# Normed layer: forgetting attention, stick-breaking attention, window pooling, gated output projection

A Trainium2 kernel in Tile, and a series of changes to it. Each change is traced through the code, then its result is given.

The kernel runs five phases over 128-row blocks: two groups of forgetting attention (`Fox`), a stick-breaking attention (`Stick`), a window pooling (`Pool`) and a gated output projection (`Out`). Matmul operands are split into FP16 high and low parts, and `projections` is one generator whose steps `advance` mixes with the `qk` and `pv` work of earlier units. `opening` handles the first block from F32 weights kept in `held` and `heldf`, then `load` turns them into FP16 slots. `negc` carries the cumulated forget terms; it shares the single `aux` slot of pool `big` with `held`, and `spread` fills it block by block by DMA. Tile supplies the semaphores and slots, while `manual_schedule` fixes the code order of the tensor engine throughout and of all engines in the opening.

## The inputs

The reference program's inputs, by name, type and shape:

~~~text
x: float32 [1, 2048, 1024]
norm_g: float32 [1, 1024]
w_in: float32 [1, 1024, 3592]
b_f: float32 [1, 8]
q_norm_g: float32 [1, 64]
k_norm_g: float32 [1, 64]
w_pool: float32 [1, 4, 64, 64]
pool_scale: float32 [1, 256]
w_out: float32 [1, 1024, 1024]
~~~

## The kernel

This version passes the check below.

~~~python
import math
from contextlib import ExitStack
import concourse.bass as bass
import concourse.tile as tile
from concourse import mybir
from concourse._compat import with_exitstack
from concourse.masks import make_identity
F32 = mybir.dt.float32
F16 = mybir.dt.float16
BF16 = mybir.dt.bfloat16
AF = mybir.ActivationFunctionType
ALU = mybir.AluOpType
AX = mybir.AxisListType
PSUM = bass.MemoryType.PSUM
DRAM = bass.MemoryType.DRAM
P = 128
KT = 8
D = 1024
HD = 64
NH = 4
EPS = 1e-6
HS = 1024.0
WS = 32768.0
QS = 4096.0
PS = 16384.0
BS = 1024.0
NEG = -2.0 ** 120
LB = 5
LEAD = 10
DEPTH = 3
TB = 5
PB = 5
FHIA = "sv"
FHIB = "v"
FLO = "gg"
SHI = "sv"
SLO = "gg"
SA = "v"
LX = 3
PAT = [9, 9, 10, 10, 11, 11, 12, 12, 13, 13, 14, 14, 15, 15, 15, 15]
XTRA = 32
LEAD0 = 8
LEADS = {}
VB = 5
GB = 1
XD = 8
HQ = "yyyyyyyy"
HF = 3
LAH = (1, 1, 1, 1, 1)
XB = 2
HPX = (0, 0, 0, 0, 0)
QB4 = "y"
QW = "y"
QPARK = "s"
QLX = "s"
QGAT = "s"
QCD = "g"
QSPR = "s"
QMIX = "y"
QOL = "s"
QOR = "s"
QOUT = "y"
PN = 4
MN = 2
ML = 1
OA = 1
IA = (1,)
IB = (0, 15)
IS = (0, 15)
IO = (0,)
M1 = 2
M2 = 1
M3 = 3
M4 = 1
HOOK = 3
X1 = 1
X0 = 2
PBK = 5
CU0 = 3
RO0 = 6
LTA = (16, 16, 20)
LTB = (16, 16, 20)
LTS = (10, 10, 10)
KB = 5
QB = 1
QNB = 1
QTB = 3
WINDOWS = (2, 4, 8, 16)
@with_exitstack
def hybrid(ctx: ExitStack, tc, xN, w_in, w_out, ng, b_f, qg, kg, w_pool, p_scale, bands, out):
    nc = tc.nc
    v, s, g, t, sy = nc.vector, nc.scalar, nc.gpsimd, nc.tensor, nc.sync
    S = xN.shape[0]
    NT = S // P
    CH = min(1024, S)
    const = ctx.enter_context(tc.tile_pool(name="const", bufs=1))
    wpl = ctx.enter_context(tc.tile_pool(name="wpl", bufs=KT))
    big = ctx.enter_context(tc.tile_pool(name="big", bufs=1))
    xp = ctx.enter_context(tc.tile_pool(name="xp", bufs=2))
    at = ctx.enter_context(tc.tile_pool(name="at", bufs=2))
    sm = ctx.enter_context(tc.tile_pool(name="sm", bufs=3))
    pj = ctx.enter_context(tc.tile_pool(name="pj", bufs=3, space=PSUM))
    ps = ctx.enter_context(tc.tile_pool(name="ps", bufs=2, space=PSUM))
    po = ctx.enter_context(tc.tile_pool(name="po", bufs=1, space=PSUM))
    def pick(pattern, k):
        return {"v": v, "g": g, "s": s}[pattern[k % len(pattern)]]
    def dq(k):
        return {"y": sy, "s": s, "g": g}[k]
    dr = ctx.enter_context(tc.tile_pool(name="dr", bufs=1, space=DRAM))
    mix = [dr.tile([P, D], F32, name=f"mix{j}", tag=f"mix{j}") for j in range(NT)]
    gat = [dr.tile([P, D], F32, name=f"gat{j}", tag=f"gat{j}") for j in range(NT)]
    xTd = [dr.tile([P, 2, KT, P], F16, name=f"xTd{j}", tag=f"xTd{j}") for j in range(NT)]
    cd = [dr.tile([8, P], F32, name=f"cd{j}", tag=f"cd{j}") for j in range(NT)]
    s.preload_act_table_set("natural_log_exp_and_others")
    ident = const.tile([P, P], F32, name="ident")
    make_identity(nc, ident)
    ones = const.tile([P, P], F32, name="ones")
    g.memset(ones, 1.0)
    tri = const.tile([P, P], F32, name="tri")
    g.affine_select(tri, ones, [[-1, P]], ALU.is_ge, 0.0, base=0, channel_multiplier=1)
    id16 = const.tile([P, P], BF16, name="id16")
    g.tensor_copy(id16, ident)
    zero = at.tile([P, P], BF16, name="zero", tag="oa")
    g.memset(zero, 0.0)
    cmask = const.tile([P, P], BF16, name="cmask")
    g.affine_select(cmask, zero, [[1, P]], ALU.is_ge, NEG, base=0, channel_multiplier=-1)
    ngt = const.tile([P, KT], F32, name="ngt")
    bft = const.tile([P, 8], F32, name="bft")
    qgt = const.tile([P, HD], F32, name="qgt")
    kgt = const.tile([P, HD], F32, name="kgt")
    gain = const.tile([P, HD], F32, name="gain")
    gmax = const.tile([P, 1], F32, name="gmax")
    ginv = const.tile([P, 1], F32, name="ginv")
    c1 = const.tile([P, 1], F32, name="c1")
    c1i = const.tile([P, 1], F32, name="c1i")
    def gains():
        v.tensor_tensor(gain, qgt, kgt, ALU.mult)
        v.tensor_reduce(gmax, gain, AX.X, ALU.max, apply_absolute_value=True)
        v.tensor_scalar(gmax, gmax, 1e-20, None, ALU.max, ALU.bypass)
        v.reciprocal(ginv, gmax)
        v.tensor_scalar(gain, gain, ginv[:, 0:1], None, ALU.mult, ALU.bypass)
        v.tensor_scalar(c1, gmax, 1.0 / (8.0 * QS * QS), None, ALU.mult, ALU.bypass)
        v.reciprocal(c1i, c1)
    tiny = const.tile([P, 1], F32, name="tiny")
    g.memset(tiny, 1e-30)
    nsum = const.tile([P, 8], F32, name="nsum")
    g.memset(nsum, 0.0)
    def rsqrt(y, a, n, tag):
        l_ = sm.tile([P, n], F32, name=f"l_{tag}", tag=f"rs{n}")
        s.activation(l_, a, AF.Ln)
        s.activation(y, l_, AF.Exp, scale=-0.5)
        q_ = sm.tile([P, n], F32, name=f"q_{tag}", tag=f"rs{n}")
        v.tensor_tensor(q_, y, y, ALU.mult)
        v.tensor_tensor(q_, q_, a, ALU.mult)
        v.tensor_scalar(q_, q_, -0.5, 1.5, ALU.mult, ALU.add)
        v.tensor_tensor(y, y, q_, ALU.mult)
    class Weights:
        def __init__(self, name, src, c0, widths, gains):
            self.name, self.src, self.c0, self.widths, self.gains = name, src, c0, widths, gains
            self.n = sum(widths)
            self.fa = const.tile([P, KT * len(widths)], F32, name=f"fa{name}")
            self.nf = KT * len(widths)
        def raw(self, kt, a, what):
            c = self.c0 + sum(self.widths[:a])
            wr = xp.tile([P, self.widths[a]], F32, name=f"{what}{self.name}_{kt}_{a}", tag="raw", bufs=LX)
            dq(QW).dma_start(wr, self.src[kt * P:(kt + 1) * P, c:c + self.widths[a]])
            return wr
        def measure(self, kt):
            for a, n in enumerate(self.widths):
                wr = self.raw(kt, a, "wm")
                junk = at.tile([P, n], BF16, name=f"jk{self.name}_{kt}_{a}", tag="pp", bufs=PB)
                acc = self.fa[:, a * KT + kt:a * KT + kt + 1]
                s.activation(junk, wr, AF.Square, scale=ngt[:, kt:kt + 1] if self.gains else 1.0, accum_out=acc)
        def scale(self):
            nm = self.name
            fs = sm.tile([P, 2], F32, name=f"fs{nm}", tag="fs", bufs=1)
            g.memset(fs, 0.0)
            v.tensor_reduce(fs[:, 0:1], self.fa[:, 0:self.nf], AX.X, ALU.add)
            pb = ps.tile([P, 1024], F32, name=f"pb{nm}", tag="sp")
            t.matmul(pb[:, 0:2], ones, fs, start=True, stop=True)
            sw = const.tile([P, 1], F32, name=f"sw{nm}")
            s.activation(sw, pb[:, 0:1], AF.Ln, bias=tiny[:, 0:1])
            s.activation(sw, sw, AF.Exp, scale=-0.5)
            v.tensor_scalar(sw, sw, WS, None, ALU.mult, ALU.bypass)
            iw = const.tile([P, 1], F32, name=f"iw{nm}")
            v.reciprocal(iw, sw)
            ks = const.tile([P, KT], F32, name=f"ks{nm}")
            if self.gains:
                v.tensor_scalar(iw, iw, 1.0 / HS, None, ALU.mult, ALU.bypass)
                v.tensor_scalar(ks, ngt, sw[:, 0:1], None, ALU.mult, ALU.bypass)
            else:
                v.tensor_copy(ks, sw.broadcast_to([P, KT]))
            self.ks, self.iw, self.sw = ks, iw, sw
        def load(self, into):
            self.w = []
            for kt in range(KT):
                row = []
                for a, n in enumerate(self.widths):
                    wr = self.raw(kt, a, "wr")
                    wt = into(kt, a)
                    sc = self.ks[:, kt:kt + 1]
                    s.activation(wt[:, 0, :], wr, AF.Copy, scale=sc)
                    v.scalar_tensor_tensor(wt[:, 1, :], wr, sc, wt[:, 0, :], ALU.mult, ALU.subtract)
                    row.append(wt)
                self.w.append(row)
                yield kt
        def slots(self, kt, a):
            if a:
                return const.tile([P, 2, self.widths[a]], F16, name=f"w{self.name}_{kt}_{a}")
            return wpl.tile([P, 2, self.widths[a]], F16, name=f"w{self.name}_{kt}", tag="w")
        def fetch(self, kt):
            n = self.widths[0]
            if kt == 0:
                self.held = big.tile([P, KT, n], F32, name="held", tag="aux")
                self.heldf = at.tile([P, KT, self.widths[1]], F32, name="heldf", tag="qn", bufs=QNB)
                s.dma_start(self.heldf, self.src[:, self.c0 + n:self.c0 + self.n].rearrange("(k p) c -> p k c", p=P))
                self.raw = lambda kt, a, what: self.heldf[:, kt] if a else self.held[:, kt]
            sy.dma_start(self.held[:, kt], self.src[kt * P:(kt + 1) * P, self.c0:self.c0 + n])
        def weigh(self, kt, eng):
            held = self.held[:, kt]
            junk = at.tile([P, self.widths[0]], BF16, name=f"jh_{kt}", tag="pp", bufs=PB)
            acc = self.fa[:, kt:kt + 1]
            if eng is s:
                s.activation(junk, held, AF.Square, scale=ngt[:, kt:kt + 1], accum_out=acc)
            else:
                v.tensor_tensor_reduce(junk, held, held, self.g2[:, kt:kt + 1], 0.0, ALU.mult, ALU.add, acc)
        def weigh_few(self):
            self.g2 = sm.tile([P, KT], F32, name="g2", tag="g2", bufs=1)
            v.tensor_tensor(self.g2, ngt, ngt, ALU.mult)
            jf = sm.tile([P, KT, 8], F32, name="jf", tag="jf", bufs=1)
            v.tensor_tensor(jf, self.heldf, ngt.unsqueeze(2).broadcast_to([P, KT, 8]), ALU.mult)
            v.tensor_tensor(jf, jf, jf, ALU.mult)
            v.tensor_reduce(self.fa[:, KT:KT + 1], jf, AX.XY, ALU.add)
    def project(psum, x, w, a, c0, n):
        for kt in range(KT):
            wt = w.w[kt][a]
            for i, (xa, wa) in enumerate(((0, 0), (0, 1), (1, 0))):
                t.matmul(psum, x[:, xa, kt, :], wt[:, wa, c0:c0 + n], start=(kt == 0 and i == 0), stop=(kt == KT - 1 and i == 2))
            yield
    def together(gens, extra=None):
        for kt in range(KT):
            if extra:
                next(extra)
            for gen in gens:
                next(gen)
                yield
    def pairs16(hi, lo, src, scale):
        s.activation(hi, src, AF.Copy, scale=scale)
        v.scalar_tensor_tensor(lo, src, scale, hi, ALU.mult, ALU.subtract)
    def rows_of(j):
        xn = xp.tile([P, D], F32, name=f"xn{j}", tag="raw", bufs=LX)
        sy.dma_start(xn, xN[j * P:(j + 1) * P, :])
        return xn
    def squares(j, xn):
        junk = at.tile([P, D], BF16, name=f"xj{j}", tag="pp", bufs=PB)
        ssq = sm.tile([P, 1], F32, name=f"ssq{j}", tag="ssq")
        s.activation(junk, xn, AF.Square, accum_out=ssq)
        return ssq
    def unit_of(j, ssq):
        v.tensor_scalar(ssq, ssq, 1.0 / D, EPS, ALU.mult, ALU.add)
        r = sm.tile([P, 1], F32, name=f"r{j}", tag="r")
        rsqrt(r, ssq, 1, f"x{j}")
        v.tensor_scalar(r, r, HS, None, ALU.mult, ALU.bypass)
        return r
    def make_x(j, rows=None):
        if rows is None:
            xn = rows_of(j)
            rows = xn, unit_of(j, squares(j, xn))
        xn, r = rows
        return transpose_rows(xn, r, f"x{j}", j)
    def transpose_rows(src, scale, tag, park=None):
        pp = at.tile([P, 2 * D], F16, name=f"pp{tag}", tag="pp", bufs=PB)
        pairs16(pp[:, 0:D], pp[:, D:2 * D], src, scale[:, 0:1])
        x = xp.tile([P, 2, KT, P], F16, name=f"xT{tag}", tag="xT", bufs=XB)
        sy.dma_start_transpose(x.rearrange("p a k t -> p (a k) t"), pp)
        if park is not None:
            keep_x(park, x)
        return x
    def keep_x(j, x):
        dq(QPARK).dma_start(xTd[j], x)
    def load_x(j, ph):
        x = xp.tile([P, 2, KT, P], F16, name=f"xT{ph}{j}", tag="xT", bufs=XB)
        dq(QLX).dma_start(x, xTd[j])
        return x
    def chunks(base):
        c0 = base
        while c0 < S:
            e = min(S, (c0 // CH + 1) * CH)
            yield c0, e
            c0 = e
    def scores(h, qT, Kc, c0, c1_, tag, mask):
        sp = ps.tile([P, 1024], F32, name=f"sp{tag}", tag="sp")
        off = c0 % CH
        b = c0
        while b < c1_:
            e = min(c1_, (b // 512 + 1) * 512)
            m_ = mask and b == c0
            for a in range(2):
                t.matmul(sp[:, b - c0 + off:e - c0 + off], qT[:, a * NH + h, :], Kc[b // 512][:, h, b % 512:b % 512 + e - b], start=(a == 0), stop=(a == 1 and not m_))
            if m_:
                t.matmul(sp[:, off:off + P], id16, cmask, start=False, stop=True)
            b = e
        return sp[:, off:off + c1_ - c0]
    def split_t(p32, n, tag, hi_eng, lo_eng):
        pp = at.tile([P, 2 * CH], F16, name=f"pp{tag}", tag="pp", bufs=PB)
        hi, lo = pp[:, 0:n], pp[:, n:2 * n]
        if hi_eng is s:
            s.copy(hi, p32)
        else:
            hi_eng.tensor_copy(hi, p32)
        lo_eng.tensor_tensor(lo, p32, hi, ALU.subtract)
        tt = at.tile([P, 2 * CH // P, P], F16, name=f"tt{tag}", tag="tt", bufs=TB)
        sy.dma_start_transpose(tt[:, :2 * n // P, :], pp[:, :2 * n])
        return tt
    def pv(o, h, parts, Vc):
        first = True
        for n_, (c0, c1_, tt) in enumerate(parts):
            nb = (c1_ - c0) // P
            for b in range(nb):
                jj = c0 // P + b
                vt = Vc[jj // 4][:, jj % 4, h, :]
                last = n_ == len(parts) - 1 and b == nb - 1
                t.matmul(o[:, 0:P], tt[:, b, :], vt, start=first, stop=False)
                t.matmul(o[:, 0:HD], tt[:, nb + b, :], vt[:, 0:HD], start=False, stop=last)
                first = False
    def heads(ap):
        return ap.rearrange("p (h d) -> p h d", h=NH)
    def stacks(tag, j, qsrc, ksrc, sc, Kc):
        qs = at.tile([P, 2, NH, P], F16, name=f"qs{tag}", tag="qs", bufs=QB)
        ks = at.tile([P, NH, P], F16, name=f"ks{tag}", tag="ks")
        qh, ql = qs[:, 0, :, 0:HD], qs[:, 0, :, HD:P]
        pairs16(ks[:, :, 0:HD], ks[:, :, HD:P], heads(ksrc), sc)
        pairs16(qh, ql, heads(qsrc), sc)
        v.tensor_copy(qs[:, 1, :, HD:P], qh)
        v.tensor_copy(qs[:, 1, :, 0:HD], ql)
        qT = at.tile([P, 2 * NH, P], F16, name=f"qT{tag}", tag="qT", bufs=QTB)
        if j % 4 == 3:
            Kc[j // 4] = big.tile([P, NH, 512], F16, name=f"K{tag}", tag="K", bufs=KB)
        o_ = (j % 4) * P
        sy.dma_start_transpose(Kc[j // 4][:, :, o_:o_ + P], ks.rearrange("p h d -> p (h d)"))
        sy.dma_start_transpose(qT, qs.rearrange("p a h d -> p (a h d)"))
        return qT
    def values(ph, i, j, Vc, src):
        if i % 4 == 0:
            Vc[j // 4] = big.tile([P, 4, NH, P], F16, name=f"V{ph}_{i}", tag="V", bufs=VB)
        vt = Vc[j // 4][:, j % 4, :, :]
        pairs16(vt[:, :, 0:HD], vt[:, :, HD:P], heads(src), 1.0 / WS)
    ring = [0]
    def keep_gate(ph, i, j, src, iw, c):
        if ph == "p" or ph == "s" and i > 2:
            gt = phases[3].spare(2 + ring[0] % 5)
            ring[0] += 1
        else:
            gt = at.tile([P, 256], F32, name=f"gt{ph}_{i}", tag="gt", bufs=GB)
        s.activation(gt, src, AF.Copy, scale=iw[:, 0:1])
        dq(QGAT).dma_start(gat[j][:, c:c + 256], gt)
    class Fox:
        def __init__(self, ph, w, cols):
            self.ph, self.w, self.cols = ph, w, cols
            self.first = ph == "a"
            self.col = 0 if self.first else 256
            self.Vc = {}
            self.ctx = {}
            self.late = None
        def start(self):
            ph = self.ph
            self.Kc = {}
            self.negc = big.tile([P, NH, S], F32, name=f"negc{ph}", tag="aux")
            iw = self.w.iw
            self.i2 = const.tile([P, 1], F32, name=f"i2{ph}")
            v.tensor_scalar(self.i2, iw, iw[:, 0:1], 1.0 / HD, ALU.mult, ALU.mult)
            self.iq = const.tile([P, 1], F32, name=f"iq{ph}")
            v.tensor_scalar(self.iq, iw, QS, None, ALU.mult, ALU.bypass)
            self.iv = const.tile([P, 1], F32, name=f"iv{ph}")
            v.tensor_scalar(self.iv, iw, WS, None, ALU.mult, ALU.bypass)
        def x(self, i):
            j = NT - 1 - i
            return make_x(j) if self.first else load_x(j, self.ph)
        def forget(self, i, j, x, cff):
            pf = pj.tile([P, 512], F32, name=f"pf{i}", tag="pj")
            for _ in project(pf[:, 0:8], x, self.w, 1, cff, 8):
                pass
            return pf, self.logs(i, pf)
        def logs(self, i, pf, scale=None):
            u = sm.tile([P, 8], F32, name=f"u{i}", tag="u")
            v.scalar_tensor_tensor(u, pf[:, 0:8], (self.w.iw if scale is None else scale)[:, 0:1], bft, ALU.mult, ALU.add)
            e = sm.tile([P, 8], F32, name=f"e{i}", tag="e")
            s.activation(e, u, AF.Abs)
            s.activation(e, e, AF.Exp, scale=-1.0)
            w1 = sm.tile([P, 8], F32, name=f"w1{i}", tag="w1")
            v.tensor_scalar(w1, e, 1.0, None, ALU.add, ALU.bypass)
            lw = sm.tile([P, 8], F32, name=f"lw{i}", tag="lw")
            s.activation(lw, w1, AF.Ln)
            v.scalar_tensor_tensor(w1, w1, 1.0, e, ALU.subtract, ALU.subtract)
            v.tensor_tensor(lw, lw, w1, ALU.subtract)
            v.tensor_scalar(u, u, -1.0, 0.0, ALU.mult, ALU.max)
            nl = sm.tile([P, 8], F32, name=f"nl{i}", tag="nl")
            v.tensor_tensor(nl, lw, u, ALU.add)
            v.tensor_scalar(nl, nl, c1i[:, 0:1], None, ALU.mult, ALU.bypass)
            return nl
        def cumulate(self, i, j, pf, nl):
            t.matmul(pf[:, 64:72], tri, nl, start=True, stop=False)
            t.matmul(pf[:, 64:72], ones, nsum, start=False, stop=True)
            v.tensor_tensor(nsum, nsum, nl, ALU.add)
            cn = sm.tile([P, 8], F32, name=f"cn{i}", tag="cn")
            v.tensor_copy(cn, pf[:, 64:72])
            return pf, cn
        def rows(self, i, j, pf, cn):
            t.transpose(pf[0:8, 128:256], cn, ident)
            cr = sm.tile([8, P], F32, name=f"cr{i}", tag="cr")
            v.tensor_copy(cr, pf[0:8, 128:256])
            dq(QCD).dma_start(cd[j], cr)
        def begin(self, xn):
            self.pf0 = po.tile([P, 512], F32, name="pf0", tag="o")
            self.both = ps.tile([P, 1024], F32, name="pqkv0", tag="sp")
            xt = ps.tile([P, 1024], F32, name="xt0", tag="sp")
            for kt in range(KT):
                t.transpose(xt[:, kt * P:(kt + 1) * P], xn[:, kt * P:(kt + 1) * P], ident)
            self.xg = at.tile([P, KT, P], F32, name="xg0", tag="tt", bufs=TB)
            v.tensor_tensor(self.xg, xt.rearrange("p (k b) -> p k b", k=KT), ngt.unsqueeze(2).broadcast_to([P, KT, P]), ALU.mult)
        def direct(self, kt):
            w = self.w
            edge = dict(start=kt == 0, stop=kt == KT - 1)
            t.matmul(self.pf0[:, 0:8], self.xg[:, kt], w.heldf[:, kt], **edge)
            for c in (0, 512):
                t.matmul(self.both[:, c:c + 512], self.xg[:, kt], w.held[:, kt, c:c + 512], **edge)
        def rescale(self, r):
            rr = sm.tile([P, 1], F32, name="r0", tag="r0", bufs=1)
            v.tensor_scalar(rr, r, 1.0 / HS, None, ALU.mult, ALU.bypass)
            f0 = sm.tile([P, 1], F32, name="f0", tag="f0", bufs=1)
            v.tensor_scalar(f0, r, self.w.sw[:, 0:1], None, ALU.mult, ALU.bypass)
            self.qkv0 = at.tile([P, 1024], F32, name="qkv0", tag="L", bufs=LB)
            s.activation(self.qkv0[:, 0:512], self.both[:, 0:512], AF.Copy, scale=f0[:, 0:1])
            s.activation(self.qkv0[:, 512:1024], self.both[:, 512:1024], AF.Copy, scale=f0[:, 0:1])
            self.late = (self.pf0, self.logs(0, self.pf0, rr), 0)
        def opened(self):
            j = NT - 1
            pqk, pvg = self.qkv0[:, 0:512], self.qkv0[:, 512:1024]
            self.ctx[0] = self.normed(0, j, pqk)
            values(self.ph, 0, j, self.Vc, pvg[:, 0:256])
            keep_gate(self.ph, 0, j, pvg[:, 256:512], self.w.iw, 0)
        def belated(self, n):
            if self.late and n == CU0:
                pf, nl, i = self.late
                self.pfc = self.cumulate(i, NT - 1 - i, pf, nl)
            elif self.late and n == RO0:
                i = self.late[2]
                self.rows(i, NT - 1 - i, *self.pfc)
                self.spread(NT - 1 - i)
                self.late = None
        def spread(self, j):
            h0 = 0 if self.first else NH
            blk = slice(j * P, (j + 1) * P)
            dq(QSPR).dma_start(self.negc[:, :, blk], cd[j][h0:h0 + NH, :].partition_broadcast(P))
        def proj(self, i, x):
            ph, w = self.ph, self.w
            j = NT - 1 - i
            cq, cv, cff = self.cols
            h0 = 0 if self.first else NH
            if self.first and i == 0:
                for _ in range(16):
                    yield
                return
            pqk = pj.tile([P, 512], F32, name=f"pqk{ph}_{i}", tag="pj")
            if i in (IA if self.first else IB):
                pvg = pj.tile([P, 512], F32, name=f"pvg{ph}_{i}", tag="pj")
                extra = None
                if cff is not None:
                    pf = pj.tile([P, 512], F32, name=f"pf{i}", tag="pj")
                    extra = project(pf[:, 0:8], x, w, 1, cff, 8)
                n = 0
                for _ in together([project(pqk, x, w, 0, cq, 512), project(pvg, x, w, 0, cv, 512)], extra):
                    n += 1
                    self.belated(n)
                    yield
                if cff is not None:
                    nl = self.logs(i, pf)
                    self.late = (pf, nl, i)
                self.ctx[i] = self.normed(i, j, pqk)
                if cff is None:
                    self.spread(j)
                values(ph, i, j, self.Vc, pvg[:, 0:256])
                keep_gate(ph, i, j, pvg[:, 256:512], w.iw, h0 * HD)
                return
            if cff is not None:
                pf, nl = self.forget(i, j, x, cff)
            n = 0
            for _ in project(pqk, x, w, 0, cq, 512):
                n += 1
                self.belated(n)
                yield
            if cff is not None:
                pf, cn = self.cumulate(i, j, pf, nl)
            qT = self.normed(i, j, pqk)
            pvg = pj.tile([P, 512], F32, name=f"pvg{ph}_{i}", tag="pj")
            n = 0
            for _ in project(pvg, x, w, 0, cv, 512):
                n += 1
                if n == 3 and cff is not None:
                    self.rows(i, j, pf, cn)
                yield
            self.spread(j)
            values(ph, i, j, self.Vc, pvg[:, 0:256])
            keep_gate(ph, i, j, pvg[:, 256:512], w.iw, h0 * HD)
            self.ctx[i] = qT
        def normed(self, i, j, pqk):
            ph = self.ph
            qn = at.tile([P, 512], F32, name=f"qn{ph}_{i}", tag="qn", bufs=QNB)
            s.activation(qn, pqk, AF.Square)
            ss = sm.tile([P, 8], F32, name=f"ss{ph}_{i}", tag="ss")
            v.tensor_reduce(ss, qn.rearrange("p (h d) -> p h d", d=HD), AX.X, ALU.add)
            v.tensor_scalar(ss, ss, self.i2[:, 0:1], EPS, ALU.mult, ALU.add)
            f = sm.tile([P, 8], F32, name=f"f{ph}_{i}", tag="f")
            rsqrt(f, ss, 8, f"qk{ph}_{i}")
            v.tensor_scalar(f, f, self.iq[:, 0:1], None, ALU.mult, ALU.bypass)
            v.tensor_tensor(qn.rearrange("p (h d) -> p h d", d=HD), pqk.rearrange("p (h d) -> p h d", d=HD),
                            f.unsqueeze(2).broadcast_to([P, 2 * NH, HD]), ALU.mult)
            g.tensor_tensor(heads(qn[:, 256:512]), heads(qn[:, 256:512]), gain.unsqueeze(1).broadcast_to([P, NH, HD]), ALU.mult)
            return stacks(f"{ph}_{i}", j, qn[:, 0:256], qn[:, 256:512], 1.0, self.Kc)
        def qk(self, i, h):
            ph, negc = self.ph, self.negc
            j = NT - 1 - i
            qT = self.ctx[i]
            cs = list(chunks(j * P))
            n_ = len(cs)
            mm = sm.tile([P, 2], F32, name=f"mm{ph}_{i}_{h}", tag="mm")
            ls = []
            for a, (c0, c1_) in enumerate(cs):
                tag = f"{ph}_{i}_{h}_{a}"
                sp = scores(h, qT, self.Kc, c0, c1_, tag, a == 0)
                lt = at.tile([P, CH], F32, name=f"L{tag}", tag="L", bufs=LB)
                lt = lt[:, :c1_ - c0]
                v.tensor_tensor_reduce(lt, sp, negc[:, h, c0:c1_], c1[:, 0:1], 4 * NEG if a == 0 else mm[:, a - 1:a],
                                       ALU.add, ALU.max, mm[:, a:a + 1])
                ls.append(lt)
            nm = sm.tile([P, 1], F32, name=f"nm{ph}_{i}_{h}", tag="nm")
            v.tensor_scalar(nm, mm[:, n_ - 1:n_], -1.0, math.log(PS), ALU.mult, ALU.add)
            la = sm.tile([P, 2], F32, name=f"la{ph}_{i}_{h}", tag="la")
            parts = []
            for a, (c0, c1_) in enumerate(cs):
                s.activation(ls[a], ls[a], AF.Exp, bias=nm[:, 0:1], accum_out=la[:, a:a + 1])
                tt = split_t(ls[a], c1_ - c0, f"{ph}_{i}_{h}_{a}", pick(FHIA if ph == "a" else FHIB, h + a), pick(FLO, h + a))
                parts.append((c0, c1_, tt))
            if n_ == 2:
                v.tensor_tensor(la[:, 0:1], la[:, 0:1], la[:, 1:2], ALU.add)
            rl = sm.tile([P, 1], F32, name=f"rl{ph}_{i}_{h}", tag="rl", bufs=6)
            v.reciprocal(rl, la[:, 0:1])
            v.tensor_tensor(rl, rl, self.iv, ALU.mult)
            return parts, rl
        def pv(self, i, h, parts, rl):
            j = NT - 1 - i
            if h == 0:
                self.om = at.tile([P, 256], F32, name=f"om{self.ph}_{i}", tag="om")
            self.finish(self.om, h, parts, rl, f"{self.ph}_{i}_{h}")
            if h == NH - 1:
                c = self.col
                dq(QMIX).dma_start(mix[j][:, c:c + 256], self.om)
        def finish(self, om, h, parts, scale, tag):
            o = po.tile([P, 512], F32, name=f"o{tag}", tag="o")
            pv(o, h, parts, self.Vc)
            oa = at.tile([P, HD], F32, name=f"oa{tag}", tag="oa")
            s.activation(oa, o[:, 0:HD], AF.Copy, scale=scale[:, 0:1])
            v.scalar_tensor_tensor(om[:, h * HD:(h + 1) * HD], o[:, HD:P], scale[:, 0:1], oa, ALU.mult, ALU.add)
    class Stick(Fox):
        def __init__(self, w):
            self.ph, self.w = "s", w
            self.Vc, self.ctx, self.late = {}, {}, None
            self.first = False
            self.col = 768
        def start(self):
            iw = self.w.iw
            self.Kc = {}
            self.c2 = const.tile([P, 1], F32, name="c2")
            v.tensor_scalar(self.c2, iw, iw[:, 0:1], WS * WS / 8.0, ALU.mult, ALU.mult)
            self.nc2 = const.tile([P, 1], F32, name="nc2")
            v.tensor_scalar(self.nc2, self.c2, -1.0, None, ALU.mult, ALU.bypass)
            self.io = const.tile([P, 1], F32, name="io")
            v.tensor_scalar(self.io, iw, WS / PS, None, ALU.mult, ALU.bypass)
        def proj(self, i, x):
            w = self.w
            j = NT - 1 - i
            pqk = pj.tile([P, 512], F32, name=f"pqks_{i}", tag="pj")
            if i in IS:
                pvg = pj.tile([P, 512], F32, name=f"pvgs_{i}", tag="pj")
                yield from together([project(pqk, x, w, 0, 0, 512), project(pvg, x, w, 0, 512, 512)])
            else:
                yield from project(pqk, x, w, 0, 0, 512)
            qT = stacks(f"s_{i}", j, pqk[:, 0:256], pqk[:, 256:512], 1.0 / WS, self.Kc)
            if i not in IS:
                pvg = pj.tile([P, 512], F32, name=f"pvgs_{i}", tag="pj")
                yield from project(pvg, x, w, 0, 512, 512)
            values("s", i, j, self.Vc, pvg[:, 0:256])
            keep_gate("s", i, j, pvg[:, 256:512], w.iw, 768)
            self.ctx[i] = qT
        def qk(self, i, h):
            j = NT - 1 - i
            qT = self.ctx[i]
            parts = []
            rprev = None
            for a, (c0, c1_) in enumerate(chunks(j * P)):
                tag = f"s_{i}_{h}_{a}"
                n = c1_ - c0
                sp = scores(h, qT, self.Kc, c0, c1_, tag, False)
                beta = at.tile([P, CH], F32, name=f"be{tag}", tag="L", bufs=LB)
                s.activation(beta[:, :n], sp, AF.Sigmoid, scale=self.c2[:, 0:1])
                rr = at.tile([P, CH + 1], F32, name=f"rr{tag}", tag="L", bufs=LB)
                gg = rr[:, 1:n + 1]
                s.activation(gg, sp, AF.Sigmoid, scale=self.nc2[:, 0:1])
                if a == 0:
                    g.affine_select(beta[:, 0:P], beta[:, 0:P], [[1, P]], ALU.is_gt, 0.0, base=0, channel_multiplier=-1)
                    g.affine_select(gg[:, 0:P], gg[:, 0:P], [[1, P]], ALU.is_gt, 1.0, base=0, channel_multiplier=-1)
                if rprev is None:
                    g.memset(rr[:, 0:1], PS)
                    init = PS
                else:
                    g.tensor_copy(rr[:, 0:1], rprev)
                    init = rprev
                v.tensor_tensor_scan(gg, gg, gg, init, ALU.mult, ALU.bypass)
                rprev = rr[:, n:n + 1]
                pick(SA, h + a).tensor_tensor(beta[:, :n], beta[:, :n], rr[:, 0:n], ALU.mult)
                tt = split_t(beta[:, :n], n, tag, pick(SHI, h + a), pick(SLO, h + a))
                parts.append((c0, c1_, tt))
            return parts, self.io
    class Pool:
        ph = "p"
        def __init__(self, w):
            self.w = w
            self.px = {}
        def x(self, i):
            return load_x(NT - 1 - i, "p")
        def fetch(self):
            self.bt = self.aux[:, 8192:10240].rearrange("p (a k b) -> p a k b", a=4, k=4)
            self.wpt = self.aux[:, 10240:10752].bitcast(F32).rearrange("p (a b) -> p a b", a=2)
            self.pst = self.aux[:, 10752:11264].bitcast(F32)
            dq(QB4).dma_start(self.aux[:, 8192:10240].rearrange("p (a b) -> p a b", a=16), bands)
            dq(QB4).dma_start(self.wpt, w_pool)
            dq(QB4).dma_start(self.pst, p_scale.partition_broadcast(P))
        def start(self):
            iw = self.w.iw
            v.tensor_scalar(self.pst, self.pst, iw[:, 0:1], WS / BS, ALU.mult, ALU.mult)
        def proj(self, i, x):
            w = self.w
            j = NT - 1 - i
            pp = pj.tile([P, 512], F32, name=f"pp_{i}", tag="pj")
            n = 0
            for _ in project(pp, x, w, 0, 0, 512):
                n += 1
                if n == PN and i > 0:
                    self.pool(i - 1)
                elif n == MN and i > ML:
                    self.mixp(i - 1 - ML)
                yield
            o_ = 11264 + 512 * (i % 3)
            pxh, pxl = self.aux[:, o_:o_ + 256], self.aux[:, o_ + 256:o_ + 512]
            pairs16(pxh, pxl, pp[:, 0:256], 1.0 / WS)
            keep_gate("p", i, j, pp[:, 256:512], w.iw, 512)
            self.px[i] = (pxh, pxl)
        def spare(self, k):
            o_ = 12800 + 512 * k
            return self.aux[:, o_:o_ + 512].bitcast(F32)
        def pool(self, i):
            pxh, pxl = self.px[i]
            if i:
                prh, prl = self.px[i - 1]
                terms = ((pxh, 0), (pxl, 0), (prh, 1), (prl, 1))
            else:
                terms = ((pxh, 2), (pxl, 2), (pxh, 3))
            pw = pj.tile([P, 512], F32, name=f"pw_{i}", tag="pj")
            for k in range(4):
                o_ = (k % 2) * HD
                dst = pw[o_:o_ + HD, (k // 2) * P:(k // 2) * P + P]
                kc = slice(k * HD, (k + 1) * HD)
                for n, (px, b) in enumerate(terms):
                    t.matmul(dst, px[:, kc], self.bt[:, b, k, :], start=n == 0, stop=n == len(terms) - 1)
            s.copy(self.spare(i % 2), pw[:, 0:256])
        def mixp(self, i):
            j = NT - 1 - i
            pws = self.spare(i % 2)
            py = pj.tile([P, 512], F32, name=f"py_{i}", tag="pj")
            for k in range(2):
                t.matmul(py[:, k * P:(k + 1) * P], pws[:, k * P:(k + 1) * P], self.wpt[:, k, :], start=True, stop=True)
            ym = at.tile([P, 256], F32, name=f"ym_{i}", tag="om")
            v.tensor_tensor(ym, py[:, 0:256], self.pst, ALU.mult)
            dq(QMIX).dma_start(mix[j][:, 512:768], ym)
    class Out:
        ph = "o"
        def __init__(self, w):
            self.w = w
            self.sc = {}
        def start(self):
            pass
        def x(self, i):
            j = NT - 1 - i
            mt = xp.tile([P, D], F32, name=f"mt_{i}", tag="raw", bufs=LX)
            dq(QOL).dma_start(mt, mix[j])
            gt = at.tile([P, D], F32, name=f"go_{i}", tag="L", bufs=LB)
            dq(QOL).dma_start(gt, gat[j])
            sg = at.tile([P, D], F32, name=f"sg_{i}", tag="L", bufs=LB)
            s.activation(sg, gt, AF.Sigmoid)
            g.tensor_tensor(mt, mt, gt, ALU.mult)
            mx = sm.tile([P, 1], F32, name=f"mx_{i}", tag="mx")
            v.tensor_tensor(mt, mt, sg, ALU.mult)
            v.tensor_reduce(mx, mt, AX.X, ALU.max, apply_absolute_value=True)
            v.tensor_scalar(mx, mx, 1e-30, None, ALU.max, ALU.bypass)
            inv = sm.tile([P, 1], F32, name=f"inv_{i}", tag="inv")
            v.reciprocal(inv, mx)
            v.tensor_scalar(inv, inv, WS, None, ALU.mult, ALU.bypass)
            un = sm.tile([P, 1], F32, name=f"un_{i}", tag="un", bufs=4)
            v.reciprocal(un, inv)
            v.tensor_tensor(un, un, self.w.iw, ALU.mult)
            self.sc[i] = un
            return transpose_rows(mt, inv, f"m{i}")
        def proj(self, i, x):
            j = NT - 1 - i
            xn = at.tile([P, D], F32, name=f"xr_{i}", tag="L", bufs=LB)
            dq(QOR).dma_start(xn, xN[j * P:(j + 1) * P, :])
            un = self.sc.pop(i)
            if i in IO:
                prs = [pj.tile([P, 512], F32, name=f"pr_{i}_{k}", tag="pj") for k in range(2)]
                yield from together([project(prs[k], x, self.w, 0, k * 512, 512) for k in range(2)])
            for k in range(2):
                if i in IO:
                    pr = prs[k]
                else:
                    pr = pj.tile([P, 512], F32, name=f"pr_{i}_{k}", tag="pj")
                    yield from project(pr, x, self.w, 0, k * 512, 512)
                c = slice(k * 512, (k + 1) * 512)
                v.scalar_tensor_tensor(xn[:, c], pr, un[:, 0:1], xn[:, c], ALU.mult, ALU.add)
            dq(QOUT).dma_start(out[j * P:(j + 1) * P, :], xn)
    ws = [Weights("a", w_in, 0, [1024, 8], True), Weights("b", w_in, 1032, [1024], True),
          Weights("s", w_in, 2056, [1024], True),
          Weights("p", w_in, 3080, [512], True), Weights("o", w_out, 0, [1024], False)]
    phases = [Fox("a", ws[0], (0, 512, 0)), Fox("b", ws[1], (0, 512, None)), Stick(ws[2]), Pool(ws[3]), Out(ws[4])]
    def load_weights(n):
        w = ws[n]
        if n == 3:
            aux = big.tile([P, 16384], F16, name="auxp", tag="aux")
            phases[3].aux = aux
            wp = aux[:, 0:8192].rearrange("p (k a n) -> p k a n", k=KT, a=2)
            for _ in w.load(lambda kt, a: wp[:, kt]):
                pass
            phases[3].fetch()
        else:
            for _ in w.load(w.slots):
                pass
    NA = 3
    SEG = (16, 16, 16, 8, 16)
    units = [(n, i) for n in range(2) for i in range(NT)]
    for i in range(NT):
        units.append((2, i))
        units += [(3, p) for p in range(NT) if PAT[p] == i * 16 // NT]
    units += [(4, i) for i in range(NT)]
    at_seg = [0]
    for n, i in units:
        at_seg.append(at_seg[-1] + SEG[n])
    xs = {}
    made = [0]
    def need_x(u):
        while made[0] <= min(u, len(units) - 1):
            n, i = units[made[0]]
            with tc.high_priority(offset=HPX[n]):
                xs[made[0]] = phases[n].x(i)
            made[0] += 1
    def tail():
        if ML:
            phases[3].mixp(NT - 2)
        yield
        phases[3].pool(NT - 1)
        yield
        yield
        phases[3].mixp(NT - 1)
        yield
    def with_tail(gen):
        tl = tail()
        for n, _ in enumerate(gen):
            if n % 3 == 1:
                next(tl, 0)
            yield
    def projections():
        for u, (n, i) in enumerate(units):
            need_x(u + (2 if units[u + 2:u + 3] == [(4, 0)] and OA else LAH[n]))
            if i == 0 and n:
                phases[n].start()
            gen = phases[n].proj(i, xs.pop(u))
            yield from with_tail(gen) if (n, i) == (4, 0) else gen
            if i == NT - 1 and n < 3:
                load_weights((1, 2, 4)[n])
            if n == 2 and i == 1:
                load_weights(3)
    def opening():
        w, ph = ws[0], phases[0]
        w.nf = KT + 1
        last, prev = NT - 1, NT - 2
        with tc.manual_schedule():
            x0 = rows_of(last)
            s.dma_start(ngt, ng)
            for kt in range(KT):
                w.fetch(kt)
                if kt == X1:
                    x1 = rows_of(prev)
            s.dma_start(bft, b_f.partition_broadcast(P))
            s.dma_start(qgt, qg.partition_broadcast(P))
            s.dma_start(kgt, kg.partition_broadcast(P))
            s0 = squares(last, x0)
            ph.begin(x0)
            w.weigh(0, s)
            w.weigh_few()
            r0 = unit_of(last, s0)
            w.weigh(1, s)
            s1 = squares(prev, x1)
            w.weigh(2, v)
            w.weigh(3, s)
            r1 = unit_of(prev, s1)
            w.weigh(4, v)
            xs[1] = transpose_rows(x1, r1, f"x{prev}")
            w.weigh(5, s)
            w.weigh(6, v)
            w.weigh(7, s)
            gains()
            for kt in range(KT):
                if kt == PBK:
                    w.scale()
                ph.direct(kt)
            if PBK == KT:
                w.scale()
            ph.start()
            for kt in w.load(w.slots):
                if kt == HOOK:
                    ph.rescale(r0)
        ph.opened()
        keep_x(prev, xs[1])
        xs[0] = make_x(last, (x0, r0))
        made[0] = 2
    stream = projections()
    done = [0]
    def advance(k):
        while done[0] <= k:
            if next(stream, 0) == 0:
                done[0] = 1 << 30
                return
            done[0] += 1
    pending = []
    def drain(n):
        while len(pending) > n:
            ph_, i_, h_, parts, sc = pending.pop(0)
            ph_.pv(i_, h_, parts, sc)
    plan = [(n, i) for n in range(NA) for i in range(NT)]
    done_at = [at_seg[units.index(u) + 1] for u in plan]
    goal = [done_at[min(k + 1, len(plan) - 1)] + LEADS.get(k, (LTA, LTB, LTS)[k // NT][k % NT - NT] if k % NT >= NT - 3 else LEAD) for k in range(len(plan))]
    goal[-1] = at_seg[units.index((4, 0))] + XTRA
    jobs = {}
    for m, (n, i0) in enumerate(((0, M1), (1, M2), (1, M3), (2, M4)), 1):
        for kt in range(KT + 1):
            jobs.setdefault((n, min(NT - 1, i0 + kt + 2 * (kt == KT))), []).append((m, kt))
    with tc.manual_schedule(engines={mybir.EngineType.PE}):
        opening()
        for k, (n, i) in enumerate(plan):
            ph = phases[n]
            base = max(done_at[k], goal[k - 1] if k else done_at[0] + LEAD0)
            advance(base)
            for h in range(NH):
                pending.append((ph, i, h, *ph.qk(i, h)))
                advance(base + (goal[k] - base) * (h + 1) // NH)
                drain(DEPTH)
            ph.ctx.pop(i)
            for m, kt in jobs.get((n, i), ()):
                if kt < KT:
                    ws[m].measure(kt)
                else:
                    ws[m].scale()
        while pending:
            advance(done[0] + XD)
            drain(len(pending) - 1)
        advance(at_seg[-1])
def _bands():
    import numpy as np
    cur, prev, first = (np.zeros((P, 4, P), np.float32) for _ in range(3))
    for k, w in enumerate(WINDOWS):
        for q in range(P):
            cur[q:min(P, q + w), k, q] = 1.0 / w
            prev[:max(0, q + w - P), k, q] = 1.0 / w
            n = min(P - q, w)
            first[q:q + n, k, q] = np.float32(1.0) / np.float32(n)
            cur[q, k, q] -= 1.0
            first[q, k, q] -= 1.0
    cur, prev, first = cur * np.float32(BS), prev * np.float32(BS), first * np.float32(BS)
    hi = first.astype(np.float16)
    lo = (first - hi.astype(np.float32)).astype(np.float16)
    return np.concatenate([cur.astype(np.float16), prev.astype(np.float16), hi, lo], axis=1)
def _columns():
    import numpy as np
    r = np.arange
    fq, fk, fv, fg, ff = (r(0, 512), r(512, 1024), r(1024, 1536), r(1536, 2048), r(2048, 2056))
    px, pg = r(2056, 2312), r(2312, 2568)
    sb = r(2568, 3592)
    a, b = slice(0, 256), slice(256, 512)
    return np.concatenate([fq[a], fk[a], fv[a], fg[a], ff, fq[b], fk[b], fv[b], fg[b], sb, px, pg])
def kernel(**inputs):
    import numpy as np
    import concourse.bacc as bacc
    from concourse.bass_utils import run_bass_kernel_spmd
    a = {k: np.asarray(x) for k, x in inputs.items()}
    S = a["x"].shape[1]
    w_pool = np.zeros((P, 2, P), np.float32)
    for k in range(4):
        o_ = k % 2 * HD
        w_pool[o_:o_ + HD, k // 2, o_:o_ + HD] = a["w_pool"][0][k]
    arrays = {
        "xN": a["x"][0, ::-1],
        "w_in": a["w_in"][0][:, _columns()],
        "w_out": a["w_out"][0],
        "ng": a["norm_g"][0].reshape(KT, P).T,
        "b_f": a["b_f"][0],
        "qg": a["q_norm_g"][0],
        "kg": a["k_norm_g"][0],
        "w_pool": w_pool,
        "p_scale": a["pool_scale"][0],
        "bands": _bands(),
    }
    nc = bacc.Bacc("TRN2", target_bir_lowering=False, num_devices=1)
    feed, args = {}, []
    for name, arr in arrays.items():
        arr = np.ascontiguousarray(arr)
        feed[f"in_{name}_dram"] = arr
        args.append(nc.dram_tensor(f"in_{name}_dram", arr.shape, mybir.dt.from_np(arr.dtype), kind="ExternalInput").ap())
    args.append(nc.dram_tensor("out_0_dram", (S, D), F32, kind="ExternalOutput").ap())
    with tile.TileContext(nc) as tc:
        hybrid(tc, *args)
    r = run_bass_kernel_spmd(nc, [feed], core_ids=[0])
    return r.results[0]["out_0_dram"][::-1].reshape(1, S, D)
~~~

## The check

Each version is built for the chip and then run in the instruction-level simulator with its race detector on. The run must end, and the outputs must be finite and agree with the reference within bounds. A version can fail by a data race (a PSUM bank conflict among them), a semaphore race, a deadlock, NaN or inf, wrong values, a read of memory that it has not written, or a refusal by the build. The simulator fills memory that was never written with NaN and refuses most reads of bytes that still belong to an earlier tile. Tile gives a tile its slot at its first write; tiles of one tag take their slots in the order in which the code first writes them, while other ready work may be reordered; a deadlock over slots is found when the kernel is built.

## Change 1, to the kernel above

~~~diff
--- before.py
+++ after.py
@@ -76,8 +76,8 @@
 X1 = 1
 X0 = 2
 PBK = 5
-CU0 = 3
-RO0 = 6
+CU0 = 6
+RO0 = 10
 LTA = (16, 16, 20)
 LTB = (16, 16, 20)
 LTS = (10, 10, 10)
~~~

The change raises `CU0` from 3 to 6 and `RO0` from 6 to 10, so `belated` issues the deferred `cumulate`, `rows` and `spread` at later steps of a projection. Two things are to be checked: whether every `proj` that inherits a `self.late` counts `n` as far as `RO0`, and whether `spread` fills the first block of `negc` before `qk` of unit 0 reads it.

`rescale` leaves a `self.late` for unit 0. Unit 1 is in `IA`, so its loop over `together` counts `n` from 1 to 16 and passes 10; it then leaves a `late` of its own. Unit 2 is not in `IA`: `project(pqk, x, w, 0, cq, 512)` yields once per `kt`, so `n` ends at 8. The block of unit 1 is never spread, and because `late` stays set, its `nl` is cumulated again in later projections. This fault belongs to unit 2, behind the next point.

`base` for unit 0 is `done_at[0] + LEAD0` = 16 + 8 = 24, and `while done[0] <= k` makes 25 calls of `next`. Unit 0 yields 16 times, so unit 1 gets to `n` = 9. Then `ph.qk(i, h)` for head 0 issues its `v.tensor_tensor_reduce`, which reads `negc[:, h, c0:c1_]`. The first write of `negc` is the `spread` at `n` = 10, in call 26. Nothing has yet taken the one `aux` slot over from `held`, so head 0 reads bytes that still belong to `held`.

Verdict: it reads memory that it has not written, or goes out of bounds.

Result: the version read memory that it had not written, or went out of bounds.

~~~text
RuntimeError: Attempt to read data for sbuf tensor negca_320 (id: 59) accessed memory that's potentially conflicting with
  - held_191 (line 214, id: 29)
~~~

## Change 2, to the kernel above

~~~diff
--- before.py
+++ after.py
@@ -39,7 +39,7 @@
 LX = 3
 PAT = [9, 9, 10, 10, 11, 11, 12, 12, 13, 13, 14, 14, 15, 15, 15, 15]
 XTRA = 32
-LEAD0 = 8
+LEAD0 = 9
 LEADS = {}
 VB = 5
 GB = 1
@@ -72,12 +72,13 @@
 M2 = 1
 M3 = 3
 M4 = 1
-HOOK = 3
+HOOK = 4
+HOOK2 = 7
 X1 = 1
 X0 = 2
 PBK = 5
-CU0 = 3
-RO0 = 6
+CU0 = 5
+RO0 = 7
 LTA = (16, 16, 20)
 LTB = (16, 16, 20)
 LTS = (10, 10, 10)
@@ -212,13 +213,13 @@
             n = self.widths[0]
             if kt == 0:
                 self.held = big.tile([P, KT, n], F32, name="held", tag="aux")
-                self.heldf = at.tile([P, KT, self.widths[1]], F32, name="heldf", tag="qn", bufs=QNB)
+                self.heldf = sm.tile([P, KT, self.widths[1]], F32, name="heldf", tag="heldf", bufs=1)
                 s.dma_start(self.heldf, self.src[:, self.c0 + n:self.c0 + self.n].rearrange("(k p) c -> p k c", p=P))
                 self.raw = lambda kt, a, what: self.heldf[:, kt] if a else self.held[:, kt]
             sy.dma_start(self.held[:, kt], self.src[kt * P:(kt + 1) * P, self.c0:self.c0 + n])
         def weigh(self, kt, eng):
             held = self.held[:, kt]
-            junk = at.tile([P, self.widths[0]], BF16, name=f"jh_{kt}", tag="pp", bufs=PB)
+            junk = at.tile([P, self.widths[0]], BF16, name=f"jh_{kt}", tag="L", bufs=LB) if eng is s else at.tile([P, self.widths[0]], BF16, name=f"jh_{kt}", tag="pp", bufs=PB)
             acc = self.fa[:, kt:kt + 1]
             if eng is s:
                 s.activation(junk, held, AF.Square, scale=ngt[:, kt:kt + 1], accum_out=acc)
@@ -227,7 +228,7 @@
         def weigh_few(self):
             self.g2 = sm.tile([P, KT], F32, name="g2", tag="g2", bufs=1)
             v.tensor_tensor(self.g2, ngt, ngt, ALU.mult)
-            jf = sm.tile([P, KT, 8], F32, name="jf", tag="jf", bufs=1)
+            jf = at.tile([P, KT, 8], F32, name="jf", tag="oa")
             v.tensor_tensor(jf, self.heldf, ngt.unsqueeze(2).broadcast_to([P, KT, 8]), ALU.mult)
             v.tensor_tensor(jf, jf, jf, ALU.mult)
             v.tensor_reduce(self.fa[:, KT:KT + 1], jf, AX.XY, ALU.add)
@@ -365,14 +366,17 @@
         def start(self):
             ph = self.ph
             self.Kc = {}
-            self.negc = big.tile([P, NH, S], F32, name=f"negc{ph}", tag="aux")
             iw = self.w.iw
+            if not self.first:
+                self.room()
             self.i2 = const.tile([P, 1], F32, name=f"i2{ph}")
             v.tensor_scalar(self.i2, iw, iw[:, 0:1], 1.0 / HD, ALU.mult, ALU.mult)
             self.iq = const.tile([P, 1], F32, name=f"iq{ph}")
             v.tensor_scalar(self.iq, iw, QS, None, ALU.mult, ALU.bypass)
             self.iv = const.tile([P, 1], F32, name=f"iv{ph}")
             v.tensor_scalar(self.iv, iw, WS, None, ALU.mult, ALU.bypass)
+        def room(self):
+            self.negc = big.tile([P, NH, S], F32, name=f"negc{self.ph}", tag="aux")
         def x(self, i):
             j = NT - 1 - i
             return make_x(j) if self.first else load_x(j, self.ph)
@@ -808,6 +812,7 @@
             r0 = unit_of(last, s0)
             w.weigh(1, s)
             s1 = squares(prev, x1)
+            gains()
             w.weigh(2, v)
             w.weigh(3, s)
             r1 = unit_of(prev, s1)
@@ -816,7 +821,6 @@
             w.weigh(5, s)
             w.weigh(6, v)
             w.weigh(7, s)
-            gains()
             for kt in range(KT):
                 if kt == PBK:
                     w.scale()
@@ -827,10 +831,12 @@
             for kt in w.load(w.slots):
                 if kt == HOOK:
                     ph.rescale(r0)
-        ph.opened()
-        keep_x(prev, xs[1])
-        xs[0] = make_x(last, (x0, r0))
-        made[0] = 2
+                    ph.opened()
+                if kt == HOOK2:
+                    keep_x(prev, xs[1])
+                    xs[0] = make_x(last, (x0, r0))
+                    made[0] = 2
+        ph.room()
     stream = projections()
     done = [0]
     def advance(k):
~~~

The change runs `opened`, `keep_x` and `make_x` inside the weight-load loop, moves `negc` to `room`, calls `gains` earlier, and shifts `heldf`, `jf`, the scalar junk tiles and several step constants. Two things are to be checked: whether every tile written by `opened` can get its slot while `load` still reads `held` and `heldf`, and whether `belated` reaches `RO0` before `qk` needs `negc`.

In the manual schedule the work of `opened` stands after row `kt` = 4 of `load` and before rows 5 to 7. `normed` writes `qn`, whose one slot is empty because `heldf` has its own tag in `sm`. `qs`, `ks`, `qT`, `K`, `V` and `gt` are the first tiles of their tags. `qkv0` is the sixth `L` tile, behind five scalar junk tiles that nothing reads. No `aux` tile is written there. `gain` and `c1i` come from `gains()`, `i2` and `iq` from `start`, all issued earlier. So every tile gets its slot and rows 5 to 7 follow. `keep_x` and `make_x` come at `kt` = `HOOK2` = 7, after the last row. `sm` takes 256 bytes for `heldf` and loses the 256 of `jf`, which fit an `oa` slot.

`base` is 16 + 9 = 25, so `advance` makes 26 calls: 16 for unit 0, then unit 1 to `n` = 10. `RO0` = 7 is call 23, ahead of `qk` and behind every read of `held`. Unit 2 counts to 8; its `n` = 7 is call 39, and `qk` of unit 1 starts after 43 calls.

Verdict: it passes the check.

Result: the version passed the check.

## Change 3, on top of change 2

~~~diff
--- before.py
+++ after.py
@@ -39,7 +39,7 @@
 LX = 3
 PAT = [9, 9, 10, 10, 11, 11, 12, 12, 13, 13, 14, 14, 15, 15, 15, 15]
 XTRA = 32
-LEAD0 = 9
+LEAD0 = 8
 LEADS = {}
 VB = 5
 GB = 1
@@ -366,17 +366,14 @@
         def start(self):
             ph = self.ph
             self.Kc = {}
+            self.negc = big.tile([P, NH, S], F32, name=f"negc{ph}", tag="aux")
             iw = self.w.iw
-            if not self.first:
-                self.room()
             self.i2 = const.tile([P, 1], F32, name=f"i2{ph}")
             v.tensor_scalar(self.i2, iw, iw[:, 0:1], 1.0 / HD, ALU.mult, ALU.mult)
             self.iq = const.tile([P, 1], F32, name=f"iq{ph}")
             v.tensor_scalar(self.iq, iw, QS, None, ALU.mult, ALU.bypass)
             self.iv = const.tile([P, 1], F32, name=f"iv{ph}")
             v.tensor_scalar(self.iv, iw, WS, None, ALU.mult, ALU.bypass)
-        def room(self):
-            self.negc = big.tile([P, NH, S], F32, name=f"negc{self.ph}", tag="aux")
         def x(self, i):
             j = NT - 1 - i
             return make_x(j) if self.first else load_x(j, self.ph)
@@ -836,7 +833,6 @@
                     keep_x(prev, xs[1])
                     xs[0] = make_x(last, (x0, r0))
                     made[0] = 2
-        ph.room()
     stream = projections()
     done = [0]
     def advance(k):
~~~

The change puts the `negc` tile call back into `start`, removes `room`, and lowers `LEAD0` from 9 to 8. Two things are to be checked: whether the first write of `negc` into the `aux` slot comes after the last read of `held` by `load`, and whether `advance` with the shorter lead still issues `spread` for the first block before `qk` reads it.

`big.tile([P, NH, S], F32, name=f"negc{ph}", tag="aux")` in `start` writes nothing; the slot is taken at the first write, the DMA in `spread`. `held` is read by `weigh`, `direct` and `load`, the last time by the `s.activation` and `v.scalar_tensor_tensor` of row `kt` = 7. All of these are issued in `opening`, before the first `advance`, and `opened` touches no `aux` tile. The first `spread` comes from `belated` at `n` = 7 of unit 1, which is call 16 + 7 = 23. It waits for the release of `held`, and no reader of `held` needs `negc`, so the wait ends.

`base` is `done_at[0] + LEAD0` = 16 + 8 = 24, which gives 25 calls of `next`. Unit 0 uses 16, so unit 1 reaches `n` = 9. `CU0` = 5 and `RO0` = 7 both lie inside, and the block is spread before `qk` of unit 0. For the `late` of unit 1, unit 2 counts to 8; `n` = 7 is call 39, and `qk` of unit 1 starts after 43 calls.

Verdict: it passes the check.

Result: the version passed the check.

## Change 4, on top of change 2

~~~diff
--- before.py
+++ after.py
@@ -213,13 +213,13 @@
             n = self.widths[0]
             if kt == 0:
                 self.held = big.tile([P, KT, n], F32, name="held", tag="aux")
-                self.heldf = sm.tile([P, KT, self.widths[1]], F32, name="heldf", tag="heldf", bufs=1)
+                self.heldf = at.tile([P, KT, self.widths[1]], F32, name="heldf", tag="qn", bufs=QNB)
                 s.dma_start(self.heldf, self.src[:, self.c0 + n:self.c0 + self.n].rearrange("(k p) c -> p k c", p=P))
                 self.raw = lambda kt, a, what: self.heldf[:, kt] if a else self.held[:, kt]
             sy.dma_start(self.held[:, kt], self.src[kt * P:(kt + 1) * P, self.c0:self.c0 + n])
         def weigh(self, kt, eng):
             held = self.held[:, kt]
-            junk = at.tile([P, self.widths[0]], BF16, name=f"jh_{kt}", tag="L", bufs=LB) if eng is s else at.tile([P, self.widths[0]], BF16, name=f"jh_{kt}", tag="pp", bufs=PB)
+            junk = pj.tile([P, self.widths[0]], BF16, name=f"jh_{kt}", tag="pj") if eng is s else at.tile([P, self.widths[0]], BF16, name=f"jh_{kt}", tag="pp", bufs=PB)
             acc = self.fa[:, kt:kt + 1]
             if eng is s:
                 s.activation(junk, held, AF.Square, scale=ngt[:, kt:kt + 1], accum_out=acc)
~~~

The change returns `heldf` to the `qn` tag and places the junk tiles of the scalar `weigh` calls, still BF16, in the PSUM pool `pj`. Two things are to be checked: whether the BF16 output of `s.activation` is a legal write to a `pj` tile, and whether `load` has finished reading `heldf` before `normed`, called from `opened`, first writes its `qn` tile.

The scalar `weigh` calls are those for `kt` 0, 1, 3, 5 and 7; each writes a `[P, 1024]` BF16 junk tile, 2048 bytes, into a one-bank `pj` slot. The Trainium skill's page "PSUM — Partial Sum Buffer" states that a ScalarE write starting in PSUM must have a 4-byte dtype, so this write breaks the rule. The compiler back end applies that rule; Tile allots slots earlier, on leaving the `TileContext`, so the next fault is met first.

`heldf` now holds the only slot of tag `qn` (`QNB` = 1). `load` yields after each row, and at `kt == HOOK` = 4 `opened` calls `normed`, whose `s.activation(qn, pqk, AF.Square)` is the first write of the next `qn` tile. It waits for the release of `heldf`. That release needs rows 5 to 7, where `s.activation(wt[:, 0, :], wr, AF.Copy, scale=sc)` reads `heldf[:, kt]`. In the manual schedule those activations stand behind the `Square` on the same scalar engine. One slot, held by a tile whose last readers queue behind its next writer: the circle is closed.

Verdict: it deadlocks.

Result: the version deadlocked.

~~~text
DeadlockException: Deadlock detected!
Tile fss_9136 (needed by I-9137, InstMemset from kernel.py::178) is waiting for a slot of tag 'fs' of pool 'sm' (bufs=1); all of that tag's slots are held by fsb_4816.
Tile xn11_887 (needed by I-888, InstDMACopy from kernel.py::253) is waiting for a slot of tag 'raw' of pool 'xp' (bufs=3); all of that tag's slots are held by xn12_633, xn13_440, xn15_188.
Tile qna_0_378 (needed by I-379, InstActivation from kernel.py::513) is waiting for a slot of tag 'qn' of pool 'at' (bufs=1); all of that tag's slots are held by heldf_192.
Tile negca_439 (needed by I-507, InstDMACopy from kernel.py::458) is waiting for a slot of tag 'aux' of pool 'big' (bufs=1); all of that tag's slots are held by held_191.
[cut]
~~~

## Change 5, on top of change 2

~~~diff
--- before.py
+++ after.py
@@ -39,7 +39,7 @@
 LX = 3
 PAT = [9, 9, 10, 10, 11, 11, 12, 12, 13, 13, 14, 14, 15, 15, 15, 15]
 XTRA = 32
-LEAD0 = 9
+LEAD0 = 8
 LEADS = {}
 VB = 5
 GB = 1
@@ -77,8 +77,8 @@
 X1 = 1
 X0 = 2
 PBK = 5
-CU0 = 5
-RO0 = 7
+CU0 = 6
+RO0 = 10
 LTA = (16, 16, 20)
 LTB = (16, 16, 20)
 LTS = (10, 10, 10)
~~~

The change lowers `LEAD0` from 9 to 8 and raises `CU0` from 5 to 6 and `RO0` from 7 to 10. Two things are to be checked: whether the steps that `advance` takes before `qk` of unit 0 include the `spread` of its `negc` block, and whether the projection that handles the `self.late` left by unit 1 has a step numbered `RO0`.

`done_at[0]` is 16, so `base` for unit 0 is 16 + 8 = 24, and `while done[0] <= k` makes 25 calls of `next`. Unit 0 of the first phase yields 16 times without work. Calls 17 to 25 are steps `n` = 1 to 9 of unit 1. `cumulate` at `n` = 6 is among them; `rows` and `spread` at `n` = 10 are call 26. The loop over heads issues `ph.qk(i, h)` before its next `advance`, so head 0 reads `negc[:, h, c0:c1_]` in `v.tensor_tensor_reduce` with no write of `negc` in front of it. The single `aux` slot was last filled by `held`, and the read falls on bytes that still belong to it.

Unit 1 leaves its own `late`. Unit 2 is not in `IA`, and its `project(pqk, x, w, 0, cq, 512)` yields 8 times, so no step carries the number 10 and the block of unit 1 is never spread. This is a second fault, but unit 2 starts at call 33, after the read of head 0.

Verdict: it reads memory that it has not written, or goes out of bounds.

Result: the version read memory that it had not written, or went out of bounds.

~~~text
RuntimeError: Attempt to read data for sbuf tensor negca_439 (id: 99) accessed memory that's potentially conflicting with
  - held_191 (line 215, id: 29)
~~~

## Change 6, to the kernel above

~~~diff
--- before.py
+++ after.py
@@ -218,7 +218,7 @@
             sy.dma_start(self.held[:, kt], self.src[kt * P:(kt + 1) * P, self.c0:self.c0 + n])
         def weigh(self, kt, eng):
             held = self.held[:, kt]
-            junk = at.tile([P, self.widths[0]], BF16, name=f"jh_{kt}", tag="pp", bufs=PB)
+            junk = at.tile([P, self.widths[0]], BF16, name=f"jh_{kt}", tag="L", bufs=LB) if eng is s else at.tile([P, self.widths[0]], BF16, name=f"jh_{kt}", tag="pp", bufs=PB)
             acc = self.fa[:, kt:kt + 1]
             if eng is s:
                 s.activation(junk, held, AF.Square, scale=ngt[:, kt:kt + 1], accum_out=acc)
@@ -227,7 +227,7 @@
         def weigh_few(self):
             self.g2 = sm.tile([P, KT], F32, name="g2", tag="g2", bufs=1)
             v.tensor_tensor(self.g2, ngt, ngt, ALU.mult)
-            jf = sm.tile([P, KT, 8], F32, name="jf", tag="jf", bufs=1)
+            jf = at.tile([P, KT, 8], F32, name="jf", tag="oa")
             v.tensor_tensor(jf, self.heldf, ngt.unsqueeze(2).broadcast_to([P, KT, 8]), ALU.mult)
             v.tensor_tensor(jf, jf, jf, ALU.mult)
             v.tensor_reduce(self.fa[:, KT:KT + 1], jf, AX.XY, ALU.add)
~~~

The change puts the junk tiles of the scalar `weigh` calls under the `L` tag, leaving the vector ones under `pp`, and moves `jf` to the `oa` tag. Two things are to be checked: whether the `L` slots rotate through the junk tiles to `qkv0` without a circular wait, and whether `jf` fits an `oa` slot and shares the tag safely with `zero` and the later `oa` tiles.

The calls with `eng is s` are those for `kt` 0, 1, 3, 5 and 7: five junk tiles for the `LB` = 5 slots of `L`. Each is 1024 × 2 = 2048 bytes, below the slot size set by the F32 `CH + 1`-wide `rr` tiles. Each is written by one `Square` that reads `held` and `ngt`, and nothing reads it afterwards. `qkv0` is the sixth `L` tile, first written in `rescale` at `kt == HOOK`, behind all five on the scalar engine. None of them needs `qkv0`, so a slot comes free. Under `pp` remain the junk of `weigh` 2, 4 and 6, the two `squares` tiles and the split rows, each released by work already issued.

`jf` is 8 × 8 × 4 = 256 bytes; `zero` has 128 × 2 and the `oa` tiles of `finish` 64 × 4, also 256. Pool `at` gives the tag two slots. `zero` takes one and is read only to build `cmask`; `jf` takes the other and ends at the `v.tensor_reduce` into `fa`. Neither waits for an `oa` tile, so both slots are released for `finish`.

Verdict: it passes the check.

Result: the version passed the check.
